# A change to a kernel

A Trainium2 kernel in raw Bass. Each change is traced through the code before it is run; then its result is given, and at the end why.

## The inputs

From the reference program:

~~~python
D_MODEL = 1024
BATCH = 1
SEQ = 512
DEPTH = 1
DEC_BATCH = 8
DEC_SEQ = 4
PAST_LEN = 256
PAGE_SIZE = 128
D_RNN = D_MODEL
RNN_BLOCKS = 16
RNN_BLOCK_W = D_RNN // RNN_BLOCKS
CONV_W = 4
LRU_C = 8.0
N_HEADS = 8
HEAD_DIM = 64
ATT_W = N_HEADS * HEAD_DIM
IDX_HEADS = 8
IDX_DIM = 64
TOPK_MAX = 256
QBLOCK = 128
N_BUCKETS = 32
MAX_DISTANCE = 128
D_FF = ((-(-8 * D_MODEL // 3) + 255) // 256) * 256
P_DIM = 256
EPS = 1e-6
IN_WIDTHS = (D_RNN, D_RNN, ATT_W, ATT_W, ATT_W, IDX_HEADS * IDX_DIM, IDX_DIM, IDX_HEADS, D_MODEL, D_MODEL)
D_IN = sum(IN_WIDTHS)
kernel_name = 'hybrid_rglru_dsa_decoder_step'
~~~

The reference program's inputs, by name, type and shape:

~~~text
x_prompt: float32 [1, 512, 1024]
x_sample: float32 [8, 4, 1024]
p_prompt: float32 [1, 1, 512, 256]
p_sample: float32 [1, 8, 4, 256]
cache_k: float32 [1, 20, 128, 8, 64]
cache_v: float32 [1, 20, 128, 8, 64]
cache_idx_k: float32 [1, 20, 128, 64]
state_rglru_h: float32 [1, 8, 1024]
state_conv: float32 [1, 8, 3, 1024]
page_table: int32 [8, 2]
rel_bias: float32 [32, 8]
norm_mix: float32 [1, 1024]
w_in: float32 [1, 1024, 6216]
conv_w: float32 [1, 4, 1024]
conv_b: float32 [1, 1024]
w_rg_a: float32 [1, 16, 64, 64]
b_rg_a: float32 [1, 1024]
w_rg_x: float32 [1, 16, 64, 64]
b_rg_x: float32 [1, 1024]
lru_lambda: float32 [1, 1024]
w_rnn_out: float32 [1, 1024, 1024]
w_att_out: float32 [1, 512, 1024]
w_o: float32 [1, 1024, 1024]
norm_ffn: float32 [1, 1024]
w_ffn_gate: float32 [1, 1024, 2816]
w_ffn_up: float32 [1, 1024, 2816]
w_ffn_down: float32 [1, 2816, 1024]
norm_ple: float32 [1, 1024]
w_ple_gate: float32 [1, 1024, 1024]
w_ple_proj: float32 [1, 256, 1024]
norm_final: float32 [1024]
~~~

## The kernel

This version passes the check below. Parts that the changes do not touch are left out, as marked.

~~~python
from contextlib import ExitStack
import numpy as np
import concourse.bass as bass
from concourse import mybir
F32 = mybir.dt.float32
F32R = mybir.dt.float32r
I32 = mybir.dt.int32
ALU = mybir.AluOpType
ACT = mybir.ActivationFunctionType
P = 128
D = 1024
DC = D // P
SEQ = 512
NB = 8
NJ = 4
NS = NB * NJ
T = SEQ + NS
HT = T // 2
TT = SEQ // P
NH = 8
HD = 64
ATT = NH * HD
HP = NH // 2
# ... lines 24 to 41 left out
RING = 4
# ... lines 43 to 51 left out
R_MIX, R_FFN, R_PLE, R_FIN, R_CW, R_CB, R_BA, R_BX, R_LAM, R_SC, R_SH = 0, 1, 2, 3, 4, 8, 9, 10, 11, 12, 36
NR = 44
C_CP, C_CS, C_HP, C_HS, NC = 0, 3, 27, 28, 36
W_AT = dict(xr=0, gr=D, q=2 * D, k=2 * D + ATT, v=2 * D + 2 * ATT, iq=2 * D + 3 * ATT,
            ik=2 * D + 4 * ATT, ga=2 * D + 4 * ATT + HD + NH, gb=3 * D + 4 * ATT + HD + NH)
def plan_tiles():
# ... lines 58 to 66 left out
    for j in range(DC):
        tiles += [w_in("ga", j), square("rnn", j, "w_rnn_out", "y")]
    for j in range(DC):
        tiles += [w_in("gb", j), square("att", j, "w_att_out", "o", HP)]
    tiles += [square("wo", j, "w_o", "m") for j in range(DC)]
    tiles += [square("pp", j, "w_ple_proj", "p", PD // P) for j in range(DC)]
    for f0, fn in FFN_HALVES:
        for f in range(f0, f0 + fn):
            tiles += [square("gate", f, "w_ffn_gate", "h"), square("up", f, "w_ffn_up", "h")]
        half = fn // 2
        for j in range(DC):
            tiles.append(("down", j, [("w_ffn_down", f0 + half * k, half, P * j, P, "f", half * k)
# ... lines 79 to 82 left out
UNITS = [(t, k, u) for t, (_, _, us) in enumerate(TILES) for k, u in enumerate(us)]
FIRST = {}
for _n, (_t, _k, _u) in enumerate(UNITS):
    FIRST.setdefault(TILES[_t][:2] if TILES[_t][0] != "down" else ("down", TILES[_t][1], UNITS[_n][2][1] >= FA), _n)
FIRST_TILE = {}
for _t, (_k, _j, _u) in enumerate(TILES):
    FIRST_TILE.setdefault(_k, _t)
NTH = {}
for _t, (_k, _j, _u) in enumerate(TILES):
# ... lines 92 to 97 stand in the diff
    jobs += ["ik"] + [("idx", s) for s in range(NH * (TT - 1))] + ["iwcol", "sidx"]
    jobs += [("kout", t) for t in range(TT + 1)]
    for b in range(NB):
        jobs += [("kts", b, 0), ("kts", b, 1)]
    jobs += [("vout", t) for t in range(TT + 1)] + [("smask", 0), ("smask", 1)]
    for c in range(DC):
# ... lines 104 to 111 stand in the diff
        jobs += [("y", t, 0), ("y", t, 1)]
    return jobs
AUX = {name: n for n, name in enumerate(plan_aux())}
def bias_onehot():
    n = np.maximum(LMAX - np.arange(LW), 0)
# ... lines 117 to 122 left out
def hybrid_decoder_step(nc, a, o):
# ... lines 124 to 126 left out
    def place(name, shape, dt=F32, over=None, plus=0):
        size = 4 * int(np.prod(shape[1:]))
        if over is None:
            spot[name] = free[0]
            free[0] += (size + 31) // 32 * 32
        else:
            spot[name] = spot[over] + plus
        assert spot[name] + size <= 229344, (name, spot[name] + size - 229344)
        return nc.alloc_sbuf_tensor_at(name, shape, dt, offset=spot[name])
    wraw = place("wraw", [P, RING, UC, P])
    whi = place("whi", [P, RING, UC, P], F32R)
    wlo = place("wlo", [P, RING, UC, P], F32R)
# ... lines 139 to 146 left out
    iqT = place("iqT", [P, HP, T])
    ikw = place("ikw", [P, T])
    ik2 = place("ik2", [P, T])
    score = [None] + [place(f"score{i}", [P, P * (i + 1)]) for i in range(1, TT)]
    score_s = place("score_s", [NS, SK + 8])
    mask0 = place("mask0", [P, P])
# ... lines 153 to 156 left out
    vtok_s = place("vtok_s", [NS, ATT])
    lru = place("lru", [P, 8, DC])
    stat = place("stat", [P, 64])
# ... lines 160 to 164 left out
    xtok = place("xtok", [P, TT + 1, D], F32, "act_hi")
# ... lines 166 to 169 left out
    prm = place("prm", [NR, D], F32, "act_lo", 17408)
    onehot = place("onehot", [NBUCK, LW], F32, "act_lo", 21504)
    relb = place("relb", [NBUCK, NH], F32, "act_lo", 24064)
    junk = place("junk", [P, D], F32, "iqT")
    diag = place("diag", [P, TT + 1, P], F32, "iqT", 4096)
# ... lines 175 to 190 left out
    bias_s = place("bias_s", [P, SK], F32, "ikw")
    bias_n = place("bias_n", [P, NJ], F32, "ikw", 1152)
    bd = place("bd", [P, DC, 2, P], F32, "iqT")
    line = 4 * (EXT + 5)
    xe = [place(f"xe{i}", [P, EXT], F32, "x", line * i) for i in range(2)]
    xc = [place(f"xc{i}", [P, EO], F32, "x", line * (2 + i)) for i in range(2)]
    rq = place("rq", [P, EO], F32, "x", line * 4)
    ig = place("ig", [P, EO], F32, "x", line * 5)
    sq = place("sq", [P, EO], F32, "x", line * 6)
# ... lines 200 to 209 stand in the diff
    p_lo = place("p_lo", [P, PD // P, T], F32R, "ikw")
    ptok = place("ptok", [P, TT + 1, PD], F32, "qT")
    pp = place("pp", [P, DC, T], F32, "qT")
    sqacc = place("sqacc", [P, T], F32, "iqT")
    sqt = [place(f"sqt{i}", [P, T], F32, "iqT", 2176 * (1 + i)) for i in range(2)]
    rb = place("rb", [P, T], F32, "iqT", 2176 * 3)
    ytok = place("ytok", [P, TT + 1, D], F32, "h_hi")
    psD = nc.alloc_psum_tensor("psD", [P, 4, 512], F32)
    psX = [nc.alloc_psum_tensor(f"psX{i}", [P, 512], F32)[:] for i in range(4)]
    lines_d = nc.dram_tensor("bias_lines", [NH, P, LW], F32, kind="Internal").ap()
    x_d = nc.dram_tensor("x_saved", [P, DC * T], F32, kind="Internal").ap()
    ctx = ExitStack()
    with ctx:
# ... lines 223 to 226 left out
        w_loaded = sems("w_loaded", RING)
        w_hi, w_lo, w_used = sem("w_hi"), sem("w_lo"), sem("w_used")
        tile_read = sems("tile_read", 2)
# ... lines 230 to 232 left out
        kpg_in, th_in, p_in, x_back = sems("kpg_in", 2), sems("th_in", 2), sem("p_in"), sem("x_back")
        ik_dup, lines_saved, x_saved = sem("ik_dup"), sem("lines_saved"), sem("x_kept")
        out_done, ktok_out = sem("out_done"), sems("ktok_out", 2)
# ... lines 236 to 242 left out
        topk_ok, mask_ok = sem("topk_ok"), sem("mask_ok")
# ... lines 244 to 247 left out
        yt_ok, y_hi, y_lo = sem("yt_ok"), sem("y_hi"), sem("y_lo")
        tm_ok, exp_ok, p_ok, tr_done = sem("tm_ok"), sem("exp_ok"), sem("p_ok"), sem("tr_done")
# ... lines 250 to 252 left out
        def tiles_of(kind):
            return [t for t, (k, _, _) in enumerate(TILES) if k == kind]
        def acc(t):
            s = 2 * (t % 2)
            return psD[:, s:s + 2, 0:HT]
        def two(ap):
            return ap.rearrange("p (a b) -> p a b", a=2)
        def seqs(ap):
            return ap.rearrange("p (b c) -> p b c", c=ST)
        def bank(job):
            return psX[AUX[job] % 2]
        def got_tile(eng, t):
            eng.wait_ge(w_used, LAST_UNIT[t] + 1)
        def got_job(eng, job):
            eng.wait_ge(aux_done, AUX[job] + 1)
        def read_job(ins, job):
            return ins.then_inc(aux_read[AUX[job] % 2], 1)
        def read_tile(ins, t):
            return ins.then_inc(tile_read[t % 2], 1)
        def job_read(eng, job):
            n = AUX[job]
            eng.wait_ge(aux_read[n % 2], n // 2 + 1)
        def tile_is_read(eng, kind, j, last=False):
            t = NTH[(kind, j, last)]
            eng.wait_ge(tile_read[t % 2], t // 2 + 1)
# ... lines 278 to 282 left out
                tile_is_read(eng, "wo", c)
# ... lines 284 to 287 left out
        U = {k: FIRST[(k, 0)] for k in ("iq", "ik", "q", "k", "v", "xr", "ga", "gb", "wo", "pp", "pg")}
# ... lines 289 to 291 left out
        def _(sp):
            def load(n):
# ... lines 294 to 296 left out
                if n >= RING:
                    sp.wait_ge(w_lo, n - RING + 1)
                src = a[w][0, P * r0:P * (r0 + rc), c0:c0 + cc].rearrange("(c p) n -> p c n", p=P)
                sp.dma_start(wraw[:, n % RING, 0:rc, 0:cc], src).then_inc(w_loaded[n % RING], 16)
# ... lines 301 to 329 left out
            sp.dma_start(x_d, x[:].rearrange("p c t -> p (c t)")).then_inc(x_saved, 16)
# ... lines 331 to 333 left out
            for n in range(RING, 8):
                load(n)
            tile_is_read(sp, "ik", 0)
            sp.dma_start(ik2[HD:P, :], ikw[0:HD, :]).then_inc(ik_dup, 16)
            load(8)
            job_read(sp, "ik")
            sp.dma_start(o["idx_k_prompt"][0, 0].rearrange("(t p) d -> p t d", p=P),
                         iktok[:, 0:TT, 0:HD]).then_inc(out_done, 16)
            sp.dma_start(o["idx_k_sample"][0].rearrange("b j d -> (b j) d"),
                         iktok[0:NS, TT, 0:HD]).then_inc(out_done, 16)
# ... lines 344 to 358 left out
            for g, w in enumerate(("w_rg_a", "w_rg_x")):
# ... lines 360 to 378 left out
            for t in range(TT + 1):
# ... lines 380 to 382 left out
                sp.dma_start(dst, vtok[:, t, :] if t < TT else vtok_s[:]).then_inc(out_done, 16)
            load(25)
            load(26)
            for b in range(2, NB):
                load(25 + b)
                sp.wait_ge(spv_b, b - 1)
# ... lines 389 to 402 stand in the diff
                src = bass.AP(tensor=lines_d.tensor, offset=LW * P * h + P - 1, ap=[[LW - 1, P], [1, SEQ]])
                sp.dma_start(th[h % 2][:], src).then_inc(th_in[h % 2], 16)
                if h >= 1:
# ... lines 406 to 412 stand in the diff
            sp.dma_start(ptok[:, 0:TT, :], a["p_prompt"][0, 0].rearrange("(t p) d -> p t d", p=P)).then_inc(p_in, 16)
            sp.dma_start(ptok[0:NS, TT, :], a["p_sample"][0].rearrange("b j d -> (b j) d")).then_inc(p_in, 16)
            while n < U["wo"] + 4:
                load(n)
                n += 1
            sp.wait_ge(m_t, DC)
            sp.dma_start(x[:].rearrange("p c t -> p (c t)"), x_d).then_inc(x_back, 16)
            while n < len(UNITS):
                load(n)
                n += 1
            for t in range(TT + 1):
# ... lines 424 to 428 left out
                sp.dma_start(dst, ytok[0:rows, t, :]).then_inc(out_done, 16)
            sp.wait_ge(out_done, 16 * (2 + TT + 1 + 4 + TT + 1))
            sp.wait_ge(ktok_out[0], 16 * 3)
            sp.wait_ge(ktok_out[1], 16 * 2)
            sp.wait_ge(x_saved, 16)
        @block.scalar
        def _(act):
# ... lines 436 to 441 left out
            def round_weights(n):
                if n >= len(UNITS):
                    return
                _, _, (_, _, rc, _, cc, _, _) = UNITS[n]
                act.wait_ge(w_loaded[n % RING], 16 * (n // RING + 1))
                if n >= RING:
                    act.wait_ge(w_used, n - RING + 1)
                sc.copy(whi[:, n % RING, 0:rc, 0:cc], wraw[:, n % RING, 0:rc, 0:cc]).then_inc(w_hi, 1)
            def norm_hi(k, c):
                act.wait_ge(n_t, DC * k + c + 1)
                if k and c == 0:
                    act.wait_ge(w_used, h_last[k])
                sc.copy(h_hi[:, c, :], hmul[c % 2][:]).then_inc(n_hi, 1)
            def root(dst, src, signal):
                sc.activation(dst, src, ACT.Sqrt).then_inc(signal, 1)
            for t in range(TT + 1):
# ... lines 458 to 463 left out
                sc.activation(junk[0:rows, :], xtok[0:rows, t, :], ACT.Square,
                              accum_out=stat[0:rows, t:t + 1]).then_inc(sq_done, 1)
            got_job(act, "prm")
            read_job(sc.copy(prmT[:], bank("prm")[:, 0:DC * NR].rearrange("p (c r) -> p c r", r=NR)), "prm")
            got_job(act, "xs")
            read_job(sc.copy(x[:, :, SEQ:T], bank("xs")[:, 0:DC * NS].rearrange("p (c s) -> p c s", s=NS)), "xs")
# ... lines 470 to 477 left out
            sc.activation(lru[:, 1, :], lru[:, 0, :], ACT.Exp, scale=-1.0).then_inc(lru_a, 1)
# ... lines 479 to 528 left out
            for kind, dst, scale in (("q", qT, HD ** -0.5), ("k", kT, 1.0), ("v", vT, 1.0)):
                for t in tiles_of(kind):
# ... lines 531 to 535 left out
                    if kind == "v" and j == 0:
                        act.wait_ge(x_saved, 16)
# ... lines 538 to 567 left out
            def conv_line(c, t):
# ... lines 569 to 576 left out
                sc.copy(seqs(xe[s][:, S0:EXT])[:, :, 0:CW - 1],
                        prmT[:, c, R_SC:R_SH].rearrange("p (b i) -> p b i", b=NB)).then_inc(xe_ok, 1)
                sc.copy(xe[s][:, CW - 1:CW - 1 + HT], ps[:, 0, :]).then_inc(xe_ok, 1)
                sc.copy(xe[s][:, CW - 1 + HT:S0], ps[:, 1, 0:SEQ - HT]).then_inc(xe_ok, 1)
                read_tile(sc.copy(seqs(xe[s][:, S0:EXT])[:, :, CW - 1:ST],
                                  ps[:, 1, SEQ - HT:HT].rearrange("p (b j) -> p b j", j=NJ)), t)
                act.wait_ge(xe_ok, 3 * (c + 1))
                tile_is_read(act, "xr", c)
                if c >= 2:
                    act.wait_ge(u_ok, c - 1)
                sc.activation(xc[s][:], xe[s][:, 0:EO], ACT.Identity, scale=prmT[:, c, R_CW:R_CW + 1],
                              bias=prmT[:, c, R_CB:R_CB + 1]).then_inc(tap0, 1)
            def gates(c):
                if c >= 1:
                    act.wait_ge(hs_ok, c)
                for g, dst in ((0, rq), (1, ig)):
                    for k in range(2):
                        job = ("gate", c, g, k)
                        got_job(act, job)
                        read_job(sc.activation(dst[:, EH * k:EH * (k + 1)], bank(job)[:, 0:EH], ACT.Tanh, scale=0.5,
                                               bias=lru[:, 4 + g, c:c + 1]), job)
                    if g == 0:
                        job_read(act, ("gate", c, 0, 0))
                        job_read(act, ("gate", c, 0, 1))
                        sc.activation(rq[:], rq[:], ACT.Tanh, scale=lru[:, 3, c:c + 1],
                                      bias=lru[:, 3, c:c + 1]).then_inc(q_lru, 1)
            def gelu_path(c, t):
                got_tile(act, t)
                if c >= 2:
                    act.wait_ge(yt_ok, c - 1)
                elif c == 0:
                    job_read(act, ("smask", 1))
                read_tile(sc.activation(two(gel[c % 2][:]), acc(t), ACT.Gelu_apprx_tanh), t)
# ... lines 610 to 614 left out
            def y_upper(c):
                act.wait_ge(yt_ok, c + 1)
                sc.copy(act_hi[:, c, :], hmul[c % 2][:]).then_inc(y_hi, 1)
            act.wait_ge(lru_v, 1)
            for c in range(DC):
# ... lines 620 to 622 left out
                conv_line(c, FIRST_TILE["xr"] + 2 * c)
# ... lines 624 to 627 left out
                round_weights(n + RING)
                if c >= 1:
                    y_upper(c - 1)
                gelu_path(c, FIRST_TILE["gr"] + 2 * c)
                round_weights(n + 1 + RING)
                n += 2
# ... lines 634 to 646 stand in the diff
                act.wait_ge(tr_done, s + 1)
                if s >= 2:
                    act.wait_ge(pv_done, s - 1)
                elif s == 0:
                    act.wait_ge(y_lo, DC)
                sc.copy(pT[s % 2][:, 0:s % TT + 1, :].rearrange("p k t -> p (k t)"), psX[2][:, 0:w])\
                    .then_inc(pT_ok, 1)
# ... lines 654 to 667 stand in the diff
                    tile_is_read(act, *(("rnn", k - 2) if k < DC + 2 else ("att", k - 2 - DC)))
                elif k == 0:
# ... lines 670 to 688 stand in the diff
                    upper(act_hi[:, j - 1, :], j - 1, m_hi, 0.5)
                if j >= 1 and j - 1 <= TT:
                    t = j - 1
                    c0, c1 = (P * t, P * (t + 1)) if t < TT else (SEQ, T)
                    got_job(act, ("p", t))
                    sc.copy(p_hi[:, :, c0:c1], bank(("p", t))[:, 0:2 * (c1 - c0)].rearrange("p (k t) -> p k t", k=2))\
# ... lines 695 to 704 left out
            for j in range(DC):
                round_weights(n + RING)
# ... lines 707 to 710 left out
            for j in range(DC):
                t = FIRST_TILE["pp"] + j
                norm_hi(1, j)
                got_tile(act, t)
                read_tile(sc.copy(two(pp[:, j, :]), acc(t)), t)
                round_weights(n + RING)
                n += 1
            k = 0
            for half, (f0, fn) in enumerate(FFN_HALVES):
                t0 = FIRST_TILE["gate"] + half * (2 * FA + DC)
                for f in range(fn):
                    t = t0 + 2 * f
                    got_tile(act, t)
                    if k >= 2:
                        tile_is_read(act, "up", k - 2)
                    read_tile(sc.activation(two(sg[k % 2][:]), acc(t), ACT.Silu), t)
                    round_weights(n + RING)
                    round_weights(n + 1 + RING)
                    n += 2
                    if f >= 1:
                        tile_is_read(act, "up", k - 1)
                        upper(act_hi[:, f - 1, :], k - 1, f_hi)
                    k += 1
                tile_is_read(act, "up", k - 1)
                upper(act_hi[:, fn - 1, :], k - 1, f_hi)
                for j in range(DC):
                    round_weights(n + RING)
                    round_weights(n + 1 + RING)
# ... lines 739 to 770 left out
        def _(dve):
# ... lines 772 to 780 left out
            def norm_scale(k, c, gain, factor):
# ... lines 782 to 788 left out
                v.scalar_tensor_tensor(hmul[c % 2][:], x[:, c, :], prmT[:, c, gain:gain + 1], factor,
                                       ALU.mult, ALU.mult).then_inc(n_t, 1)
# ... lines 791 to 804 left out
            inverse_mean(stat[:, 8:8 + TT + 1], stat[:, 0:TT + 1]).then_inc(rstd_v, 2)
# ... lines 806 to 846 left out
            v.tensor_scalar(lru[:, 5, :], prmT[:, :, R_BX], 0.5, None, ALU.mult).then_inc(lru_v, 1)
# ... lines 848 to 857 left out
            for st in range(NH * (TT - 1)):
# ... lines 859 to 864 left out
                else:
                    dve.wait_ge(idx_acc, st)
# ... lines 867 to 900 left out
            for i in range(1, TT):
                top_k(score[i], P * (i + 1), TOPK_P, P)
                to_mask(score[i][:]).then_inc(topk_ok, 1)
# ... lines 904 to 931 left out
            def conv_taps(c):
                s = c % 2
                dve.wait_ge(tap0, c + 1)
                for j in range(1, CW):
                    link(v.scalar_tensor_tensor(xc[s][:], xe[s][:, j:j + EO], prmT[:, c, R_CW + j:R_CW + j + 1],
                                                xc[s][:], ALU.mult, ALU.add))
                v.tensor_copy(stO[:, c, C_CP:C_CS], xe[s][:, SEQ:S0])
                v.tensor_copy(stO[:, c, C_CS:C_HP].rearrange("p (b i) -> p b i", b=NB),
                              seqs(xe[s][:, S0:EXT])[:, :, NJ:ST]).then_inc(xc_ok, 1)
            def recurrence(c):
                s = c % 2
                dve.wait_ge(q_lru, c + 1)
                if c:
                    dve.wait_ge(yt_ok, c)
                link(v.tensor_scalar(hs[:], rq[:], 1.0, None, ALU.add))
                link(v.reciprocal(hs[:], hs[:]))
                dve.wait_ge(sqrt_ok, c + 1)
                link(v.tensor_tensor(sq[:], sq[:], hs[:], ALU.mult))
                v.tensor_scalar(rq[:], hs[:], 2.0, -1.0, ALU.mult, ALU.add)
                job_read(dve, ("gate", c, 1, 0))
                job_read(dve, ("gate", c, 1, 1))
                link(v.scalar_tensor_tensor(ig[:], ig[:], 1.0, xc[s][:], ALU.add, ALU.mult))
                link(v.tensor_tensor(ig[:], ig[:], sq[:], ALU.mult))
# ... lines 955 to 960 left out
                v.tensor_tensor_scan(hs[:], rq[:], ig[:], 0.0, ALU.mult, ALU.add).then_inc(hs_ok, 1)
                dve.wait_ge(hs_ok, c + 1)
                v.tensor_copy(stO[:, c, C_HP:C_HS], hs[:, SEQ - 1:SEQ])
                v.tensor_copy(stO[:, c, C_HS:NC].rearrange("p (b i) -> p b i", i=1), seqs(hs[:, SEQ:EO])[:, :, ST - 1:ST])
                tile_is_read(dve, "gr", c)
# ... lines 966 to 968 left out
                link(v.tensor_tensor(hmul[s][:, 0:SEQ], hs[:, 0:SEQ], gel[s][:, 0:SEQ], ALU.mult))
                v.tensor_tensor(hmul[s][:, SEQ:T].rearrange("p (b j) -> p b j", j=NJ),
                                seqs(hs[:, SEQ:EO])[:, :, CW - 1:ST],
                                gel[s][:, SEQ:T].rearrange("p (b j) -> p b j", j=NJ), ALU.mult).then_inc(yt_ok, 1)
# ... lines 973 to 986 left out
                    sample_out_lo()
            y_lower(DC - 1)
            def logits(st):
                i = st % TT
# ... lines 991 to 1028 stand in the diff
            def merged_lower(k):
                dve.wait_ge(m_hi, k + 1)
                v.scalar_tensor_tensor(act_lo[:, k, :], hmul[k % 2][:], 0.5, act_hi[:, k, :].bitcast(F32),
                                       ALU.mult, ALU.subtract).then_inc(m_lo, 1)
            for j in range(DC):
                t = FIRST_TILE["att"] + 2 * j
                got_tile(dve, t)
                tile_is_read(dve, "gb", j)
                if j == 0:
                    dve.wait_ge(pv_done, STEPS)
# ... lines 1039 to 1041 left out
                read_tile(v.scalar_tensor_tensor(two(hmul[j % 2][:]), two(sg[j % 2][:]), 1.0, acc(t),
                                                 ALU.add, ALU.mult), t)
                tile_is_read(dve, "att", j)
                tile_is_read(dve, "rnn", j)
                v.tensor_tensor(hmul[j % 2][:], hmul[j % 2][:], x[:, j, :], ALU.add).then_inc(m_t, 1)
                if j >= 1:
                    merged_lower(j - 1)
                if j >= 1 and j - 1 <= TT:
# ... lines 1050 to 1052 left out
                    read_job(v.tensor_tensor(p_lo[:, :, c0:c1],
                                             bank(("p", tt))[:, 0:2 * (c1 - c0)].rearrange("p (k t) -> p k t", k=2),
                                             p_hi[:, :, c0:c1].bitcast(F32), ALU.subtract), ("p", tt))
            merged_lower(DC - 1)
            def add_square(k, c):
# ... lines 1058 to 1061 left out
                else:
                    dve.wait_ge(sqacc_ok, i)
                    ins = v.tensor_tensor(sqacc[:], sqacc[:], sqt[i % 2][:], ALU.add)
                ins.then_inc(sqacc_ok, 1)
            def row_factor(jobs):
                for k, job in enumerate(jobs):
                    got_job(dve, job)
                    half = rb[:, HT * k:HT * (k + 1)]
                    read_job(v.tensor_scalar(half, bank(job)[:, 0:HT], 1.0 / D, EPS, ALU.mult, ALU.add), job)
# ... lines 1071 to 1073 left out
            for j in range(DC):
                t = FIRST_TILE["wo"] + j
                got_tile(dve, t)
                read_tile(v.tensor_tensor(two(x[:, j, :]), two(x[:, j, :]), acc(t), ALU.add), t)
# ... lines 1078 to 1088 left out
                    tile_is_read(dve, "gate", k)
# ... lines 1090 to 1132 left out
            inverse_mean(stat[:, 40:40 + TT + 1], stat[:, 40:40 + TT + 1]).then_inc(fs_v, 1)
# ... lines 1134 to 1141 left out
        def _(pool):
            g_ = nc.gpsimd
# ... lines 1144 to 1148 left out
            def lower_weights(n):
# ... lines 1150 to 1154 left out
                g_.tensor_tensor(wlo[:, s, 0:rc, 0:cc], wraw[:, s, 0:rc, 0:cc], whi[:, s, 0:rc, 0:cc].bitcast(F32),
                                 ALU.subtract).then_inc(w_lo, 1)
            def norm_lo(k, c):
                pool.wait_ge(n_hi, DC * k + c + 1)
                g_.tensor_tensor(h_lo[:, c, :], hmul[c % 2][:], h_hi[:, c, :].bitcast(F32), ALU.subtract)\
                    .then_inc(n_lo_p, 1)
            def causal(ap, fill):
                return g_.affine_select(out=ap, in_=ap, compare_op=ALU.is_ge, fill=fill, base=0,
                                        pattern=[[-1, P]], channel_multiplier=1)
            def own_new_keys(ap, fill):
                v = ap.rearrange("p (b j) -> p b j", j=NJ)
                link(g_.affine_select(out=v, in_=v, compare_op=ALU.is_ge, fill=fill, base=0,
                                      pattern=[[-NJ, NB], [-1, NJ]], channel_multiplier=1))
                return g_.affine_select(out=v, in_=v, compare_op=ALU.is_ge, fill=fill, base=NJ - 1,
                                        pattern=[[NJ, NB], [0, NJ]], channel_multiplier=-1)
            link(g_.memset(ident[:], 0.0))
            g_.affine_select(out=ident[:], in_=ident[:], compare_op=ALU.not_equal, fill=1.0, base=0,
                             pattern=[[-1, P]], channel_multiplier=1).then_inc(ident_ok, 1)
            g_.memset(stat[:], 1.0).then_inc(pool_const, 1)
            g_.memset(iwtok[:], 0.0).then_inc(ident_ok, 1)
            link(g_.memset(mask0[:], 0.0))
            link(causal(mask0[:], OFF))
            for c in range(DC):
                if c < RING:
# ... lines 1179 to 1183 left out
            link(g_.memset(sel[:], 0.0))
            v = sel[:].rearrange("p g (b h j) -> p (g b) h j", b=NB // 2, h=NH)
            link(g_.affine_select(out=v, in_=v, compare_op=ALU.not_equal, fill=1.0, base=0,
                                  pattern=[[-NJ, NB], [0, NH], [-1, NJ]], channel_multiplier=1))
            link(g_.memset(hm[:], 1.0))
            link(g_.affine_select(out=hm[:], in_=hm[:], compare_op=ALU.is_ge, fill=0.0, base=0,
                                  pattern=[[-NS, NB // 2], [-NJ, NH]], channel_multiplier=1))
            g_.affine_select(out=hm[:], in_=hm[:], compare_op=ALU.is_ge, fill=0.0, base=NJ - 1,
                             pattern=[[NS, NB // 2], [NJ, NH]], channel_multiplier=-1).then_inc(pool_const, 1)
            for n in range(len(UNITS)):
                if n == U["iq"] + HP - 1:
                    all_read(pool, "iq", HP)
                    pool.wait_ge(n_t, DC)
                    link(g_.memset(iqbd[:], 0.0))
                    for h in range(2):
                        rows = slice(HD * h, HD * (h + 1))
                        dst = iqbd[rows].rearrange("p b (m h j) -> p b m h j", h=2, j=NJ)[:, :, :, h, :]
                        src = iqT[rows, :, SEQ:T].rearrange("p m (b j) -> p b m j", j=NJ)
                        for m in range(HP):
                            g_.tensor_copy(dst[:, :, m, :], src[:, :, m, :]).then_inc(iqbd_ok, 1)
                        pool.wait_ge(iqbd_ok, HP * (h + 1))
                if n == U["xr"]:
                    job_read(pool, ("vout", TT))
                    for s in range(2):
                        ins = g_.memset(xe[s][:, 0:CW - 1], 0.0)
                        if s:
                            ins.then_inc(bd_zero, 1)
                        else:
# ... lines 1212 to 1217 stand in the diff
                        pool.wait_ge(idx_acc, NH * i)
                        causal(score[i][:, P * i:P * (i + 1)], MASKED).then_inc(masked_in, 1)
                    pool.wait_ge(ss_copied, 1)
                    job_read(pool, "sidx")
                    own_new_keys(score_s[:, PAST:SK], MASKED).then_inc(masked_in, 1)
                    pool.wait_ge(masked_in, TT)
                if n == U["q"] + HP + 1:
# ... lines 1225 to 1227 left out
                    link(g_.memset(qbd[:], 0.0))
                    for h in range(2):
                        rows = slice(HD * h, HD * (h + 1))
                        for m in range(HP):
                            c0 = NJ * (2 * m + h)
                            g_.tensor_copy(qbd[rows, :, m, c0:c0 + NJ],
# ... lines 1234 to 1236 left out
                    g_.memset(bd[:], 0.0).then_inc(bd_zero, 1)
                if n == U["k"] + HP - 1:
                    pool.wait_ge(topk_ok, 1)
                    own_new_keys(score_s[:, PAST:SK], OFF).then_inc(mask_ok, 1)
                    pool.wait_ge(mask_ok, 1)
                if n == U["ga"] - 3:
# ... lines 1243 to 1260 stand in the diff
        @block.tensor
        def _(pe):
            te = nc.tensor
            def start_job(job):
                n = AUX[job]
                if n >= 2:
                    pe.wait_ge(aux_read[n % 2], n // 2)
                return bank(job)
            def end_job(ins):
                return ins.then_inc(aux_done, 1)
            def turn(out, src):
                rows = src.shape[0]
                return te.transpose(out, src, ident[0:rows, 0:rows])
            operands = {"h": (h_hi, h_lo), "y": (act_hi, act_lo), "m": (act_hi, act_lo), "f": (act_hi, act_lo),
                        "p": (p_hi, p_lo)}
            def wait_operand(n, c):
                kind = TILES[UNITS[n][0]][0]
                firsts = (0, FIRST[("gate", 0)], U["pg"])
# ... lines 1279 to 1284 left out
                elif n == U["ga"] + 1:
                    pe.wait_ge(y_lo, c + 1)
                elif n == U["gb"] + 1:
                    pe.wait_ge(o_lo, c + 1)
                    pe.wait_ge(so_lo, 2 * HP)
                elif n == U["wo"]:
                    pe.wait_ge(m_lo, c + 1)
                elif n == U["pp"]:
                    job_read(pe, ("p", TT - 1))
                    job_read(pe, ("p", TT))
                elif n in (FIRST[("down", 0, False)], FIRST[("down", 0, False)] + 1):
# ... lines 1296 to 1314 stand in the diff
                            ins = te.matmul(psD[0:cc, b0 + half, 0:HT], w[:, s, c, 0:cc],
# ... lines 1316 to 1322 stand in the diff
                    for t in range(TT):
                        pe.wait_ge(x_in[t], 16)
                for t in range(TT):
                    ins = turn(x_bank[:, P * t:P * (t + 1)], xtok[:, t, P * c:P * (c + 1)])
                end_job(ins)
# ... lines 1328 to 1330 left out
            for c in range(DC):
                ins = turn(b[:, NR * c:NR * (c + 1)], prm[:, P * c:P * (c + 1)])
# ... lines 1333 to 1335 left out
            for c in range(DC):
                ins = turn(b[:, NS * c:NS * (c + 1)], xtok[0:NS, TT, P * c:P * (c + 1)])
# ... lines 1338 to 1350 left out
            run(0)
            pe.wait_ge(idxp_in, 16 * 2 * NB * NPG)
            for n in range(4):
                b = start_job(("iks", n))
                for k in range(4):
                    ins = turn(b[:, P * k:P * (k + 1)], idxp[:, 4 * n + k].rearrange("p r d -> p (r d)"))
# ... lines 1357 to 1359 left out
            for k, job in enumerate(("lines_a", "lines_b")):
# ... lines 1361 to 1364 left out
            for g in range(2):
                ins = turn(b[:, NS * g:NS * (g + 1)], sel[:, g, :])
            end_job(ins)
            for n in range(1, U["q"]):
                run(n)
            b = start_job("ik")
            tile_is_read(pe, "ik", 0)
            kw = HD + NH
            for t in range(TT + 1):
                c0, c1 = (P * t, P * (t + 1)) if t < TT else (SEQ, T)
                ins = turn(b[0:c1 - c0, kw * t:kw * (t + 1)], ikw[0:kw, c0:c1])
# ... lines 1376 to 1455 left out
            def gate_sums(c):
                for g in range(2):
                    for k in range(2):
                        b = start_job(("gate", c, g, k))
# ... lines 1460 to 1465 left out
            def past_values(q):
                pe.wait_ge(kpg_in[q % 2], 16 * NPG * (NB // 2 + q // 2 + 1))
                g, r = q // 4, q % 4
                for m in range(HP):
                    out = psX[2][:, 64 * m + 8 * q:64 * m + 8 * q + 8]
# ... lines 1471 to 1474 left out
                    ins = te.matmul(out, vtok_s[:, P * m:P * (m + 1)], ptn[:, g, c0:c0 + 8], start=False, stop=True)
                ins.then_inc(spv_b, 1)
            for n in range(U["xr"] + 1, U["ga"]):
                run(n)
                k = n - U["xr"]
                if k == 1:
                    pe.wait_ge(mask_ok, 1)
# ... lines 1482 to 1486 left out
                if k == 2:
                    b = start_job("spt")
                    pe.wait_ge(sp_ok, 2)
                    for kk in range(NPG):
                        for g in range(2):
                            ins = turn(b[:, P * (2 * kk + g):P * (2 * kk + g + 1)], ps_s[:, g, PG * kk:PG * (kk + 1)])
                    end_job(ins)
                    b = start_job("spn")
                    for g in range(2):
                        ins = turn(b[0:NS, P * g:P * (g + 1)], ps_s[:, g, PAST:SK])
# ... lines 1497 to 1503 left out
            def attend_products(s):
                h, i = s // TT, s % TT
                w = P * (i + 1)
                b = start_job(("qk", s))
                end_job(te.matmul(b[:, 0:w], qT[head_rows(h), h // 2, P * i:w], kT[head_rows(h), h // 2, 0:w],
                                  start=True, stop=True))
            def attend_turn(s):
                i = s % TT
                pe.wait_ge(p_ok, s + 1)
                if s == 0:
                    pe.wait_ge(so_lo, 2 * HP)
# ... lines 1515 to 1521 stand in the diff
                pe.wait_ge(pT_ok, s + 1)
                if s == 0:
                    job_read(pe, ("smask", 1))
                elif s % (2 * TT) == 0:
                    pe.wait_ge(o_lo, s // (2 * TT))
                for k in range(i + 1):
                    ins = te.matmul(psX[3][head_rows(h), P * i:P * (i + 1)], vtok[:, k, HD * h:HD * (h + 1)],
# ... lines 1529 to 1553 stand in the diff
                    t = k // 2 - 1
                    c0, c1 = (P * t, P * (t + 1)) if t < TT else (SEQ, T)
                    w = c1 - c0
                    b = start_job(("p", t))
                    pe.wait_ge(p_in, 32)
                    for kk in range(2):
                        ins = turn(b[:, w * kk:w * (kk + 1)], ptok[0:w, t, P * kk:P * (kk + 1)])
                    end_job(ins)
            def sum_squares(k, jobs):
                pe.wait_ge(sqacc_ok, DC * (k + 1))
                for half, job in enumerate(jobs):
                    b = start_job(job)
                    end_job(te.matmul(b[:, 0:HT], ones[:], sqacc[:, HT * half:HT * (half + 1)], start=True, stop=True))
            for n in range(U["wo"], U["pp"]):
                run(n)
            sum_squares(0, ("ss1a", "ss1b"))
            for n in range(U["pp"], U["pg"]):
                run(n)
            sum_squares(1, ("ss2a", "ss2b"))
            for n in range(U["pg"], len(UNITS)):
                run(n)
# ... lines 1575 to 1581 left out
            for t in range(TT + 1):
                c0, c1 = (P * t, P * (t + 1)) if t < TT else (SEQ, T)
                for half in range(2):
                    b = start_job(("y", t, half))
                    for c in range(4):
                        ins = turn(b[0:c1 - c0, P * c:P * (c + 1)], pp[:, 4 * half + c, c0:c1])
# ... lines 1588 to 1592 left out
_OUTS = [("y_prompt", (1, SEQ, D)), ("y_sample", (NB, NJ, D)), ("k_prompt", (1, 1, SEQ, NH, HD)),
         ("v_prompt", (1, 1, SEQ, NH, HD)), ("idx_k_prompt", (1, 1, SEQ, HD)), ("h_prompt", (1, 1, D)),
         ("conv_prompt", (1, 1, CW - 1, D)), ("k_sample", (1, NB, NJ, NH, HD)), ("v_sample", (1, NB, NJ, NH, HD)),
         ("idx_k_sample", (1, NB, NJ, HD)), ("h_sample", (1, NB, D)), ("conv_sample", (1, NB, CW - 1, D))]
# ... lines 1597 to 1602 left out
    arrays, ins, outs = {}, {}, {}
# ... lines 1604 to 1607 left out
        ins[name] = nc.dram_tensor(f"in_{name}", array.shape, _mybir.dt.from_np(array.dtype),
                                   kind="ExternalInput").ap()
# ... lines 1610 to 1614 left out
~~~

## The check

Each version is built for the chip and then run in the instruction-level simulator with its race detector on. The run must end, and the outputs must be finite and agree with the reference within bounds. A version can fail by a data race, a semaphore race, a deadlock, NaN or inf, wrong values, a read of memory that it has not written, or a refusal by the build. The simulator fills memory that was never written with NaN and refuses most reads of bytes that still belong to an earlier tile.

## Change 1, to the kernel above

~~~diff
--- before.py
+++ after.py
@@ -92,6 +92,7 @@
     NTH[(_k, _j, _k == "down" and _u[0][1] >= FA)] = _t
 LAST_UNIT = {t: n for n, (t, _, _) in enumerate(UNITS)}
 STEPS = NH * TT
+OROW_CHUNK = 5
 def plan_aux():
     jobs = ["prm", "xs"] + [("x", c) for c in range(4)] + ["rstd_a", "rstd_b"] + [("x", c) for c in range(4, DC)]
     jobs += [("iks", n) for n in range(4)] + ["lines_a", "lines_b", "selT"]
@@ -104,8 +105,10 @@
         jobs += [("gate", c, 0, 0), ("gate", c, 0, 1), ("gate", c, 1, 0), ("gate", c, 1, 1)]
         if c == 0:
             jobs += ["spt", "spn"]
-    jobs += ["st_a", "st_b"]
-    jobs += [("qk", s) for s in range(STEPS)]
+    for s in range(STEPS):
+        jobs.append(("qk", s))
+        if s == 3:
+            jobs += ["st_a", "st_b"]
     jobs += [("p", t) for t in range(TT + 1)]
     jobs += ["ss1a", "ss1b", "ss2a", "ss2b", "ss3"]
     for t in range(TT + 1):
@@ -200,10 +203,10 @@
     stO = place("stO", [P, DC, NC], F32, "x", line * 7)
     hs = place("hs", [P, EO], F32, "tail")
     gel = [place(f"gel{i}", [P, T], F32, "tail" if i else "ikw", 2304 if i else 2176) for i in range(2)]
-    orow = place("orow", [NC, D], F32, "iqT", 0)
+    orow = place("orow", [NC, D], F32, "x", 4 * T * OROW_CHUNK)
     th = [place(f"th{i}", [P, SEQ], F32, "iqT", 2048 * i) for i in range(2)]
     tm = [place(f"tm{i}", [P, SEQ], F32, "iqT", 4096 + 2048 * i) for i in range(2)]
-    pr = [place(f"pr{i}", [P, SEQ], F32, "ikw", 2048 * i) for i in range(2)]
+    pr = [place(f"pr{i}", [P, SEQ], F32, "vtok_s" if i == 2 else "ikw", 2048 * i % 4096) for i in range(3)]
     pT = [place(f"pT{i}", [P, TT, P], F32, "hmul0", 2048 * i) for i in range(2)]
     sg = [place(f"sg{i}", [P, T], F32, "tail", 2176 * i) for i in range(2)]
     p_hi = place("p_hi", [P, PD // P, T], F32R, "vtok")
@@ -389,14 +392,8 @@
                 pages(kpg[b % 2], "cache_v", b, kpg_in[b % 2])
             for n in range(33, 39):
                 load(n)
-            job_read(sp, "st_a")
-            job_read(sp, "st_b")
-            sp.dma_start(o["conv_prompt"][0, 0], orow[C_CP:C_CS, :]).then_inc(out_done, 16)
-            sp.dma_start(o["conv_sample"][0].rearrange("b i d -> (b i) d"), orow[C_CS:C_HP, :]).then_inc(out_done, 16)
-            sp.dma_start(o["h_prompt"][0], orow[C_HP:C_HS, :]).then_inc(out_done, 16)
-            sp.dma_start(o["h_sample"][0], orow[C_HS:NC, :]).then_inc(out_done, 16)
-            sp.wait_ge(out_done, 16 * (2 + TT + 1 + 4))
             n = 39
+            job_read(sp, ("gate", DC - 1, 1, 1))
             for h in range(NH):
                 if h >= 2:
                     sp.wait_ge(tm_ok, TT * (h - 1))
@@ -406,7 +403,15 @@
                     load(n)
                     load(n + 1)
                     n += 2
-            while n < U["gb"] + 4:
+                if h == 1:
+                    job_read(sp, "st_a")
+                    job_read(sp, "st_b")
+                    sp.dma_start(o["conv_prompt"][0, 0], orow[C_CP:C_CS, :]).then_inc(out_done, 16)
+                    sp.dma_start(o["conv_sample"][0].rearrange("b i d -> (b i) d"), orow[C_CS:C_HP, :])\
+                        .then_inc(out_done, 16)
+                    sp.dma_start(o["h_prompt"][0], orow[C_HP:C_HS, :]).then_inc(out_done, 16)
+                    sp.dma_start(o["h_sample"][0], orow[C_HS:NC, :]).then_inc(out_done, 16)
+            while n < U["gb"] + RING + 1:
                 load(n)
                 n += 1
             sp.wait_ge(pv_done, STEPS)
@@ -634,13 +639,10 @@
                 gates(c)
                 lru_root(c)
             y_upper(DC - 1)
-            for k, job in enumerate(("st_a", "st_b")):
-                got_job(act, job)
-                read_job(sc.copy(orow[:, SEQ * k:SEQ * (k + 1)], bank(job)[0:NC, :]), job)
             def attend_exp(s):
                 w = P * (s % TT + 1)
                 job_read(act, ("qk", s))
-                sc.activation(pr[s % 2][:, 0:w], pr[s % 2][:, 0:w], ACT.Exp, bias=stat[:, 24 + s % 2:25 + s % 2],
+                sc.activation(pr[s % 3][:, 0:w], pr[s % 3][:, 0:w], ACT.Exp, bias=stat[:, 24 + s % 2:25 + s % 2],
                               scale=-1.0, accum_out=stat[:, 26 + s % 2:27 + s % 2]).then_inc(exp_ok, 1)
             def attend_turned(s):
                 w = P * (s % TT + 1)
@@ -654,14 +656,13 @@
             def attend_out_hi(m):
                 act.wait_ge(pv_done, 2 * TT * (m + 1))
                 sc.copy(act_hi[:, 8 + m, 0:SEQ], psX[3][:]).then_inc(o_hi, 1)
-            def attend(i):
-                for s in (2 * i, 2 * i + 1):
-                    if s < STEPS:
-                        attend_exp(s)
-                    if 1 <= s <= STEPS:
-                        attend_turned(s - 1)
-                    if s >= 9 and (s - 9) % 8 == 0:
-                        attend_out_hi((s - 9) // 8)
+            def attend(s):
+                if 2 <= s < STEPS + 2:
+                    attend_turned(s - 2)
+                if s < STEPS:
+                    attend_exp(s)
+                if s >= 10 and (s - 10) % 8 == 0:
+                    attend_out_hi((s - 10) // 8)
             def gate_tanh(k, t):
                 got_tile(act, t)
                 if k >= 2:
@@ -670,19 +671,28 @@
                     act.wait_ge(hs_ok, DC)
                     act.wait_ge(yt_ok, DC)
                 read_tile(sc.activation(two(sg[k % 2][:]), acc(t), ACT.Tanh, scale=0.5), t)
-            for j in range(DC):
-                gate_tanh(j, FIRST_TILE["ga"] + 2 * j)
+            def state_rows():
+                for k, job in enumerate(("st_a", "st_b")):
+                    got_job(act, job)
+                    read_job(sc.copy(orow[:, SEQ * k:SEQ * (k + 1)], bank(job)[0:NC, :]), job)
+            for i in range(2 * DC):
+                attend(2 * i)
+                if i % 2 == 0:
+                    gate_tanh(i // 2, FIRST_TILE["ga"] + i)
                 round_weights(n + RING)
-                attend(2 * j)
-                round_weights(n + 1 + RING)
-                attend(2 * j + 1)
-                n += 2
-            attend(2 * DC)
+                n += 1
+                attend(2 * i + 1)
+                if i == 1:
+                    state_rows()
+            attend(STEPS)
             def upper(dst, k, hi_ok, scale=1.0):
                 sc.activation(dst, hmul[k % 2][:], ACT.Copy, scale=scale).then_inc(hi_ok, 1)
             for j in range(DC):
                 gate_tanh(DC + j, FIRST_TILE["gb"] + 2 * j)
                 round_weights(n + RING)
+                if j == 0:
+                    attend(STEPS + 1)
+                    attend(STEPS + 2)
                 round_weights(n + 1 + RING)
                 if j >= 1:
                     act.wait_ge(m_t, j)
@@ -991,38 +1001,44 @@
                 w = P * (i + 1)
                 got_job(dve, ("qk", st))
                 dve.wait_ge(tm_ok, st + 1)
-                if st >= 2:
-                    dve.wait_ge(tr_done, st - 1)
-                read_job(v.tensor_tensor_reduce(pr[st % 2][:, 0:w], bank(("qk", st))[:, 0:w], tm[st % 2][:, 0:w],
+                if st >= 3:
+                    dve.wait_ge(tr_done, st - 2)
+                read_job(v.tensor_tensor_reduce(pr[st % 3][:, 0:w], bank(("qk", st))[:, 0:w], tm[st % 2][:, 0:w],
                                                 -1.0, 3.0e38, ALU.add, ALU.min, stat[:, 24 + st % 2:25 + st % 2]),
                          ("qk", st))
             def normal(st):
                 w = P * (st % TT + 1)
                 dve.wait_ge(exp_ok, st + 1)
                 link(v.reciprocal(stat[:, 28 + st % 2:29 + st % 2], stat[:, 26 + st % 2:27 + st % 2]))
-                v.tensor_scalar(pr[st % 2][:, 0:w], pr[st % 2][:, 0:w], stat[:, 28 + st % 2:29 + st % 2], None,
+                v.tensor_scalar(pr[st % 3][:, 0:w], pr[st % 3][:, 0:w], stat[:, 28 + st % 2:29 + st % 2], None,
                                 ALU.mult).then_inc(p_ok, 1)
             def attend_out_lo(m):
                 dve.wait_ge(o_hi, m + 1)
                 v.tensor_tensor(act_lo[:, 8 + m, 0:SEQ], psX[3][:], act_hi[:, 8 + m, 0:SEQ].bitcast(F32),
                                 ALU.subtract).then_inc(o_lo, 1)
-            def attend(i):
-                for st in (2 * i, 2 * i + 1):
-                    if st < STEPS:
-                        logits(st)
-                        normal(st)
-                    if st >= 9 and (st - 9) % 8 == 0:
-                        attend_out_lo((st - 9) // 8)
-            for j in range(DC):
-                attend(2 * j)
-                t = FIRST_TILE["rnn"] + 2 * j
-                got_tile(dve, t)
-                tile_is_read(dve, "ga", j)
-                if j == 0:
-                    dve.wait_ge(x_saved, 16)
-                read_tile(v.scalar_tensor_tensor(two(x[:, j, :]), two(sg[j % 2][:]), 1.0, acc(t), ALU.add, ALU.mult), t)
-                attend(2 * j + 1)
-            attend(2 * DC)
+            def attend(st):
+                if st < STEPS:
+                    logits(st)
+                if 1 <= st <= STEPS:
+                    normal(st - 1)
+                if st >= 10 and (st - 10) % 8 == 0:
+                    attend_out_lo((st - 10) // 8)
+            for i in range(2 * DC):
+                attend(2 * i)
+                if i % 2:
+                    j = i // 2
+                    t = FIRST_TILE["rnn"] + 2 * j
+                    got_tile(dve, t)
+                    tile_is_read(dve, "ga", j)
+                    if j == 0:
+                        dve.wait_ge(x_saved, 16)
+                    if j == OROW_CHUNK:
+                        dve.wait_ge(out_done, 16 * (2 + TT + 1 + 4))
+                    read_tile(v.scalar_tensor_tensor(two(x[:, j, :]), two(sg[j % 2][:]), 1.0, acc(t),
+                                                     ALU.add, ALU.mult), t)
+                attend(2 * i + 1)
+            for st in range(STEPS, STEPS + 3):
+                attend(st)
             def lower(dst, k, hi, hi_ok, lo_ok):
                 dve.wait_ge(hi_ok, k + 1)
                 v.tensor_tensor(dst, hmul[k % 2][:], hi.bitcast(F32), ALU.subtract).then_inc(lo_ok, 1)
@@ -1212,6 +1228,18 @@
                             link(ins)
                 if n - U["pp"] in range(1, DC, 2):
                     norm_lo(1, n - U["pp"])
+                if U["ga"] <= n < U["gb"]:
+                    for s in (2 * (n - U["ga"]), 2 * (n - U["ga"]) + 1):
+                        h, i = s // TT, s % TT
+                        w = P * (i + 1)
+                        if i == 0:
+                            pool.wait_ge(th_in[h % 2], 16 * (h // 2 + 1))
+                        if s == 0:
+                            pool.wait_ge(mask_ok, TT)
+                        if s >= 2:
+                            job_read(pool, ("qk", s - 2))
+                        m = mask0 if i == 0 else score[i]
+                        g_.tensor_tensor(tm[s % 2][:, 0:w], th[h % 2][:, SEQ - w:SEQ], m[:], ALU.add).then_inc(tm_ok, 1)
                 lower_weights(n + RING)
                 if n == U["q"] + HP:
                     for i in range(1, TT):
@@ -1243,18 +1271,6 @@
                     for i in range(1, TT):
                         pool.wait_ge(topk_ok, 1 + i)
                         causal(score[i][:, P * i:P * (i + 1)], OFF).then_inc(mask_ok, 1)
-                if U["ga"] <= n < U["gb"]:
-                    for s in (2 * (n - U["ga"]), 2 * (n - U["ga"]) + 1):
-                        h, i = s // TT, s % TT
-                        w = P * (i + 1)
-                        if i == 0:
-                            pool.wait_ge(th_in[h % 2], 16 * (h // 2 + 1))
-                        if s == 0:
-                            pool.wait_ge(mask_ok, TT)
-                        if s >= 2:
-                            job_read(pool, ("qk", s - 2))
-                        m = mask0 if i == 0 else score[i]
-                        g_.tensor_tensor(tm[s % 2][:, 0:w], th[h % 2][:, SEQ - w:SEQ], m[:], ALU.add).then_inc(tm_ok, 1)
                 if n == U["pg"] - 1:
                     for c in range(1, DC, 2):
                         norm_lo(2, c)
@@ -1296,19 +1312,20 @@
                     pe.wait_ge(f_lo, c + 1)
                 elif n in (FIRST[("down", 0, True)], FIRST[("down", 0, True)] + 1):
                     pe.wait_ge(f_lo, FA + c + 1)
-            def run(n):
+            def run(n, first=True, last=True):
                 t, part, (_, _, rc, _, cc, operand, k0) = UNITS[n]
                 parts = len(TILES[t][2])
                 s = n % RING
-                if part == 0 and t >= 2:
-                    pe.wait_ge(tile_read[t % 2], t // 2)
-                pe.wait_ge(w_lo, n + 1)
+                if first:
+                    if part == 0 and t >= 2:
+                        pe.wait_ge(tile_read[t % 2], t // 2)
+                    pe.wait_ge(w_lo, n + 1)
                 b0 = 2 * (t % 2)
                 if operand == "o":
                     hi, lo = act_hi[:, 8:FA, :], act_lo[:, 8:FA, :]
                 else:
                     hi, lo = operands[operand][0][:], operands[operand][1][:]
-                for c in range(rc):
+                for c in range(0 if first else rc // 2, rc if last else rc // 2):
                     wait_operand(n, k0 + c)
                     for w, m in ((whi, hi), (whi, lo), (wlo, hi)):
                         for half in range(2):
@@ -1316,7 +1333,12 @@
                                             m[:, k0 + c, HT * half:HT * (half + 1)],
                                             start=(part == 0 and c == 0 and w is whi and m is hi),
                                             stop=(part == parts - 1 and c == rc - 1 and w is wlo))
-                ins.then_inc(w_used, 1)
+                if last:
+                    ins.then_inc(w_used, 1)
+            def run_around(n, work):
+                run(n, last=False)
+                work()
+                run(n, first=False)
             def x_chunk(c):
                 x_bank = start_job(("x", c))
                 if c == 0:
@@ -1515,7 +1537,7 @@
                 else:
                     pe.wait_ge(pT_ok, s)
                 for k in range(i + 1):
-                    ins = turn(psX[2][:, P * k:P * (k + 1)], pr[s % 2][:, P * k:P * (k + 1)])
+                    ins = turn(psX[2][:, P * k:P * (k + 1)], pr[s % 3][:, P * k:P * (k + 1)])
                 ins.then_inc(tr_done, 1)
             def attend_values(s):
                 h, i = s // TT, s % TT
@@ -1529,25 +1551,27 @@
                                     pT[s % 2][:, k, :], start=(k == 0), stop=(k == i),
                                     tile_position=(0, HD * (h % 2)))
                 ins.then_inc(pv_done, 1)
+            def attend(s):
+                if s < STEPS:
+                    attend_products(s)
+                if 2 <= s < STEPS + 2:
+                    attend_turn(s - 2)
+                if 3 <= s:
+                    attend_values(s - 3)
             for n in range(U["ga"], U["gb"]):
-                run(n)
-                if n == U["ga"]:
-                    pe.wait_ge(yt_ok, DC)
+                s = 2 * (n - U["ga"])
+                run_around(n, lambda: attend(s))
+                attend(s + 1)
+                if n == U["ga"] + 1:
                     for k, job in enumerate(("st_a", "st_b")):
                         b = start_job(job)
                         for c in range(4):
                             ins = turn(b[0:NC, P * c:P * (c + 1)], stO[:, 4 * k + c, :])
                         end_job(ins)
-                last = n == U["gb"] - 1
-                s0 = 2 * (n - U["ga"])
-                for s in range(s0, s0 + (4 if last else 2)):
-                    if s < STEPS:
-                        attend_products(s)
-                    if 1 <= s <= STEPS:
-                        attend_turn(s - 1)
-                    if 2 <= s <= STEPS + 1:
-                        attend_values(s - 2)
-            for n in range(U["gb"], U["wo"]):
+            run_around(U["gb"], lambda: attend(STEPS))
+            attend(STEPS + 1)
+            attend(STEPS + 2)
+            for n in range(U["gb"] + 1, U["wo"]):
                 run(n)
                 k = n - U["gb"]
                 if k >= 2 and k % 2 == 0 and k // 2 - 1 <= TT:
~~~

### Trace

1. Hunks in order.
- `OROW_CHUNK = 5` is a new constant.
- `plan_aux`: `st_a`, `st_b` move from before `("qk",0)` to after `("qk",3)`; this touches psX[0..1], `aux_done`, `aux_read`.
- Placement: `orow` goes from iqT+0 to x+4·T·5; `pr` becomes three buffers, the third over `vtok_s`.
- SP: the orow stores move into `h == 1`; `sp.wait_ge(out_done, 16 * (2 + TT + 1 + 4))` is removed; `job_read(sp, ("gate", DC - 1, 1, 1))` is added; the weight loads before `pv_done` run one further.
- ACT: `state_rows`, `pr[s % 3]`, and attention one step at a time with turned(s-2).
- DVE: the same lag, `normal(st - 1)`, and a new `out_done` wait at j==5.
- Pool: the `tm` block moves ahead of `lower_weights`.
- PE: `run` is split in halves around `attend`; the `yt_ok` wait before the state transposes is removed.

2. Unit numbers. iq is 0-3, ik 4, q 5-8, k 9-12, v 13-16, xr/gr 17-32, ga/rnn 33-48, gb/att 49-64, wo 65. This agrees with SP's `load(25 + b)`, `range(33, 39)` and `n = 39`. STEPS is 32, so sixteen ga/rnn units at two steps each give steps 0..31.

3. Does the new AUX order match PE? PE emits qk0, qk1 in unit 33, qk2, qk3 in unit 34, then st_a, st_b at `n == U["ga"] + 1`, then qk4. The plan is the same. Two inserted jobs keep every parity. st_a waits for the read of qk2, and qk4 waits for the read of st_a, so each `aux_read` semaphore still climbs one job at a time although ACT and DVE share it. Closed.

4. Does `orow` overwrite live bytes? T is 544, so orow is x+10880..14976. With EXT 571 the line is 2304: rq 9216, ig 11520, sq 13824..16128, stO 16128..17280. orow covers parts of rq, ig and sq, and does not reach stO. ACT writes it in `state_rows` at i==1, after `gate_tanh(0)` waited `hs_ok` DC, which follows the scan. In x it meets chunks 5 (10880..13056) and 6 (13056..15232). DVE waits `out_done` 176 at j==5, before writing chunk 5: 2+5+4 DMAs at 16 each. Those are all the increments that can exist before the y stores. Closed.

5. Without the `yt_ok` wait, are the stO copies complete when PE transposes them? The second half of unit 34 runs `pe.wait_ge(y_lo, c + 1)` up to c=7. That eighth `y_lo` follows `y_hi`, which follows `yt_ok` 8, which DVE raises after its stO copies. The chain stands.

6. th and tm lie on iqT 0..8192, exactly where `bd` is. Can a th DMA land on bd while PE reads it? SP now waits for ("gate",7,1,1) to be read by ACT, so PE's last bd product is done. Pool writes tm only after `th_in`. Closed.

7. Deadlock through weights. SP at h==1 loads 39 and 40 (w_lo 36, 37, given by Pool iterations before 33), then waits for st_a, st_b. Those need ACT and PE only through i=1, with weights up to 38. For h=2, `tm_ok` 4 comes from Pool n=34, and loads 41, 42 need w_lo 38, 39 from Pool n=33, 34. At h=7, `tm_ok` 24 and w_lo 49 come from Pool n=44. The tail `n < 54` loads 53 with w_lo 50, from Pool n=45. ACT rounds 53 before attend(33), so that extra load is what lets `pv_done` reach 32. No cycle.

8. Attention rotation, first trips.
- PE attend(2): products(2), turn(0), which needs p_ok 1 from normal(0) in DVE attend(1).
- ACT attend(2): turned(0), exp(2). PE attend(3): values(0), needing pT_ok 1.
- DVE logits(3) waits `tr_done` 1, the turn that read pr[0].

Middle: PE attend(11) runs values(8), waiting `o_lo` 1; ACT attend(10) gives `o_hi` after pv_done 8 (values(7) in PE attend(10)), and DVE attend(10) gives `o_lo`.

Last: unit 49 holds attend(32); attend(33) and attend(34) finish turn(31) and values(31). ACT s=34 and DVE s=34 emit m=3. No cycle.

9. Is Pool's earlier tm necessary or harmful? Pool n=33+i writes tm(2i), tm(2i+1), needing, besides `th_in` and `mask_ok`, only logits of 2i-2 and 2i-1. `lower_weights(37+i)` afterwards may wait for unit 33+i, whose inner attend(2i) needs nothing from later Pool work. Closed.

10. Stat columns: logits(st) rewrites 24+st%2 after normal(st-2) waited for exp(st-2); exp(s) rewrites 26+s%2 only after logits(s), which DVE issues after the linked reciprocal of s-2. Splitting `run` keeps `start` at c==0 and `stop` at c==rc-1. The attention work inside it uses psX, other banks than psD's group. Closed.

11. pr[2] lies on vtok_s: 2048·2 % 4096 = 0, and 2048 bytes match ATT·4, so size is right. Who else touches those bytes?
- PE reads them in `past_values`; those products precede qk2 on PE, and logits(2) follows qk2's `aux_done`.
- SP reads them too: `sp.dma_start(dst, vtok[:, t, :] if t < TT else vtok_s[:]).then_inc(out_done, 16)`.

The first writer under the new name is logits(2), `v.tensor_tensor_reduce(pr[st % 3][:, 0:w], ...)`. It waits for qk2, `tm_ok` 3, and no `tr_done` (st is below 3).

12. Does anything tell DVE that the vtok_s store has finished reading? Its only signal is `out_done`. The printed waits on it are DVE's at j==5, which is i=11, after logits(22), and SP's at the end. The removed SP wait used to stand before the first th DMA, hence before `tm_ok` and every logits. In the new order `tm_ok` depends on `th_in`, a later DMA of the same SP queue. The Trainium skill's DMA page says completion is not FIFO per issuing engine and that ordering comes from the completion semaphore, so th_in proves nothing about the earlier store. The `spv_b` and gate waits concern PE and ACT only.

13. Could another `out_done` wait cover it? Parts of ACT and DVE between the v stores and attention are left out, so a wait for 112 there cannot be excluded. Among the printed lines none orders the store's read with the write of pr[2]. `p_hi` over `vtok` is still covered by the j==5 wait, since it comes later.

14. Weighing: queue cycles, job order, orow and the third-buffer rotation close. The riskiest access is pr[2] over vtok_s at logits(2), against the v_sample DMA. On the printed lines it is unordered because the `out_done` wait moved to i=11. The forecast is a data race, tempered by the omitted lines.

Verdict before the run: it fails with a data race (chance of passing: 40 in 100).

### Result

The version passed the check.

## Why change 1 passed

A near version deadlocked:

~~~text
DeadlockException: Deadlock detected!
simulate(): machine quiescent with 34 timeline(s) still parked — deadlock:
  core 0 I-1065: parked on SemWait { wait: SyncWait { sync_type: semaphore, id: 188, ant_name: Some("pv_done"), wait_mode: sem_ge_imm, wait_value: Some(32), wait_reg: None }, receive_overhead_ns: 0 }
  core 0 I-2151: parked on SemWait { wait: SyncWait { sync_type: semaphore, id: 101, ant_name: Some("w_loaded1"), wait_mode: sem_ge_imm, wait_value: Some(224), wait_reg: None }, receive_overhead_ns: 4 }
[cut]
~~~

From that version to this one:

~~~diff
--- before.py
+++ after.py
@@ -412,5 +412,5 @@
                     sp.dma_start(o["h_prompt"][0], orow[C_HP:C_HS, :]).then_inc(out_done, 16)
                     sp.dma_start(o["h_sample"][0], orow[C_HS:NC, :]).then_inc(out_done, 16)
-            while n < U["gb"] + 4:
+            while n < U["gb"] + RING + 1:
                 load(n)
                 n += 1
~~~

The closest call is the `pv_done` handshake. With attention lagging further, ACT's gb loop at j=0 (unit 49) runs `round_weights(n + RING)`, which is unit 53, before `attend(STEPS + 1)`. That call makes `attend_turned(31)`, whose `pT_ok` lets PE's `attend(STEPS + 2)` run `attend_values(31)` and raise `pv_done` to 32. SP must therefore load unit 53 before `sp.wait_ge(pv_done, STEPS)`. `while n < U["gb"] + RING + 1` does so: its last load is 53.

The near version stopped at 52. Its message shows both ends: one wait on `pv_done` for 32, and one on `w_loaded1` for 224. The latter is 16·(53 // 4 + 1) in slot 53 % 4 = 1, unit 53's wait. The rule comes from the code: a load that ACT needs before the last step must not sit behind SP's wait for that step. Load 53 itself needs only `w_lo` 50, from Pool's n=45.

The reuse of `vtok_s` by `pr[2]` also has a printed chain: the store, then the th load on the same SP queue, `th_in`, `tm_ok`, `logits(2)`. The Trainium skill's DMA page says that within one queue of one SDMA engine a completed later descriptor guarantees that earlier ones have finished reading. Only that read matters here. The chip was not run.

The trace in hindsight. Steps 12, 13 and 14 went wrong. Step 12 says that `th_in` "proves nothing about the earlier store", from the DMA page's statement that completion is not FIFO per issuing engine. It asked whether the store had finished reading, but its answer did not separate the finished read from the finished write. `pr[2]` overwrites the store's source, so only its reads must be finished. The same page guarantees those for earlier descriptors on an engine's queue.

Its counterexample is a later DMA on one engine. Here the th load has `ap=[[LW - 1, P], [1, SEQ]]` into 128 partitions, so k is 16 and it covers every engine the store could use. Pool's `pool.wait_ge(th_in[h % 2], 16 * (h // 2 + 1))` precedes `tm_ok` 3, for which `logits(2)` waits. Step 13 then looked for an `out_done` wait that was not needed for this overwrite. Its claim that no printed line orders the store's read with the write of `pr[2]` is false, and step 14 repeats it: the th load, `th_in` and `tm_ok` are printed and give that order. Step 7 did reach the real deadlock risk, and its line and numbers are right.

To carry over. When attention steps are delayed past a weight-rounding call, check that the loader issues that unit before its own wait on the last step. When a buffer reuses a DMA's source, separate the finished read from the finished write, and check the queue and engine count of the later DMA whose semaphore is waited on.
